# A change to a kernel

A Trainium2 kernel in raw Bass. Each change is traced through the code before it is run; then its result is given, and at the end why.

## The inputs

From the reference program:

~~~python
D_MODEL = 2048
BATCH = 1
SEQ = 256
DEPTH = 2
SSM_WIDTH = D_MODEL // 2
SSM_GROUP = 16
SSM_GROUPS = SSM_WIDTH // SSM_GROUP
SSM_STATE = 64
ATTN_WIDTH = D_MODEL - SSM_WIDTH
HEAD_DIM = 64
ATTN_HEADS = ATTN_WIDTH // (2 * HEAD_DIM)
MIX_WIDTH = SSM_WIDTH + ATTN_WIDTH
IN_WIDTH = 2 * SSM_WIDTH + 4 * ATTN_WIDTH
ROPE_THETA = 10000.0
Q_BLOCK = 128
NORM_EPS = 1e-6
DT_MIN = 1e-3
DT_MAX = 1e-1
DEPTH_2 = 1
CHUNK = 64
PLE_DIM = 256
RW_HEADS = 16
RW_HEAD_DIM = 64
RW_WIDTH = RW_HEADS * RW_HEAD_DIM
RW_DECAY_LORA = 64
RW_A_LORA = 64
RW_GATE_LORA = 160
RW_GN_EPS = 64e-5
RW_COLS = 3 * RW_WIDTH + RW_DECAY_LORA + RW_A_LORA + RW_GATE_LORA
RW_SPLITS = (RW_WIDTH, 2 * RW_WIDTH, 3 * RW_WIDTH, 3 * RW_WIDTH + RW_DECAY_LORA, 3 * RW_WIDTH + RW_DECAY_LORA + RW_A_LORA)
MLA_HEADS = 8
MLA_Q_RANK = 512
MLA_KV_RANK = 512
MLA_NOPE = 128
MLA_ROPE = 64
MLA_V = 128
MLA_COLS = MLA_Q_RANK + MLA_KV_RANK + MLA_ROPE
ROPE_BASE = 10000.0
GATE_COLS = 2 * D_MODEL
D_FF = 5632
def setup_inputs(seed=0):
    out = dict(first_inputs(seed))
    for name, value in second_inputs(seed + 1).items():
        if name != "x":
            out[name + "_2"] = value
    return out
def setup_inputs(seed=0):
    import zlib
    import numpy as np
    out = dict(_drawn_inputs(seed))
    spreads = {}
    factors = {'norm_g': 6.398,
     'ssm_a_re': 64.0,
     'ssm_a_im': 58.544,
     'ssm_b_re': 64.0,
     'ssm_b_im': 64.0,
     'ssm_c_re': 64.0,
     'ssm_c_im': 64.0,
     'ssm_log_step': 64.0,
     'b_glu': 8.0,
     'lam_q1': 3.916,
     'lam_k1': 8.0,
     'lam_q2': 8.0,
     'sub_g': 8.0,
     'rw_w2_2': 28.853,
     'rw_lnx_w_2': 32.752,
     'rw_lnx_b_2': 34.368,
     'mla_q_norm_2': 8.0,
     'mla_kv_norm_2': 8.0,
     'post_mix_norm_2': 3.713,
     'pre_ffn_norm_2': 3.775,
     'conv_b_2': 3.839,
     'post_ffn_norm_2': 18.195,
     'ple_norm_2': 23.62,
     'rw_k_k_2': 3.755,
     'rw_k_a_2': 2.902,
     'rw_r_k_2': 2.995}
    for name, (base, spread) in spreads.items():
        noise = np.random.default_rng([zlib.crc32(name.encode()), seed]).standard_normal(out[name].shape)
        drawn = base * np.exp(spread * noise) if base else spread * noise
        out[name] = __import__('jax').numpy.asarray(drawn.astype(out[name].dtype))
    for name, factor in factors.items():
        out[name] = (out[name] * factor).astype(out[name].dtype)
    return out
~~~

## The kernel

This version passes the check below. Parts that the changes do not touch are left out, as marked.

~~~python
import math
from contextlib import ExitStack
import numpy as np
import concourse.bass as bass
from concourse import mybir
F32 = mybir.dt.float32
FR = mybir.dt.float32r
I32 = mybir.dt.int32
ALU = mybir.AluOpType
ACT = mybir.ActivationFunctionType
AX = mybir.AxisListType.X
MUL, ADD, SUB, MAX, MIN = ALU.mult, ALU.add, ALU.subtract, ALU.max, ALU.min
# ... lines 13 to 20 left out
for _n, _c in PARAMS:
# ... lines 22 to 29 left out
CCOL = {}
NCON = 0
for _n, _c in CONSTS:
    CCOL[_n] = NCON
# ... lines 34 to 76 left out
    put("quad", np.broadcast_to(p[:, None] % 32 == 0, (128, 3)))
    put("nsgn", np.where(top, -1, 1))
    put("cm", np.broadcast_to(np.arange(32) > 0, (128, 32)))
    return c
NR = 3
# ... lines 82 to 88 stand in the diff
    def __init__(self, at):
        self.at = at
    def alloc(self, n):
        assert not self.at < N1 < self.at + n
        self.at += n
        assert self.at <= N1 + N2, self.at
        return self.at - n
_c = Cursor(0)
RING = _c.alloc(NR * UNIT)
X = _c.alloc(4096)
PAR = _c.alloc(NPAR)
CON = _c.alloc(NCON)
COS = _c.alloc(256)
SIN = _c.alloc(256)
MODC = _c.alloc(96)
GP = _c.alloc(16)
RS = _c.alloc(256)
RS2 = _c.alloc(256)
LAM = _c.alloc(4)
CA = _c.alloc(16)
TMP = _c.alloc(1024)
BASE = _c.at
ACC = _c.alloc(1024)
IM, QR, QI, R8, ARE, AIM, STP, RE, TH, T1, T2, CO, SI, EM1 = (_c.alloc(64) for _ in range(14))
P1, P2, PK = (_c.alloc(576) for _ in range(3))
BC0, BB = _c.alloc(512), _c.alloc(128)
CC1, VV, VX1, WI1, TM, KS = (_c.alloc(n) for n in (576, 512, 512, 512, 576, 960))
CT1 = _c.alloc(512)
# ... lines 117 to 122 stand in the diff
GB, FREE = _c.alloc(512), _c.alloc(512)
KB, VB, PQ = VT_, VT_ + 512, VT_ + 1024
XT, YT, SN = BB, SI, QR
GPM = CA
RSH = CON + CCOL["spare"]
SETS = ((CC1, VX1, WI1, CT1, CT1 + 128, CT1 + 256, CT1 + 384), (PK, FREE, WI2, ARE, ARE + 128, ARE + 256, ARE + 384))
_c = Cursor(BASE)
AR, BK, Y, G = (_c.alloc(n) for n in (4096, 4096, 2048, 2048))
KPE, KPZ, LO, GD, GD2 = (_c.alloc(256) for _ in range(5))
PL, OMM, OKA, W0H = (_c.alloc(n) for n in (64, 27, 8, 16))
TMPS = _c.at
DD, OO, MRB, DT, MRK, EE, D2, D2T = (_c.alloc(512) for _ in range(8))
Q0T, QTT, BTM = (_c.alloc(n) for n in (768, 768, 1024))
BT, KTT, KE, VTK = (_c.alloc(256) for _ in range(4))
_c = Cursor(TMPS)
LD, CU, AA, KK, RT1, RT2, LW = (_c.alloc(n) for n in (256, 256, 256, 256, 256, 256, 384))
ST_ = DD
QN, QP, KN, VV2 = AR, AR + 2048, BK, BK + 2048
CQ = TMPS + 1536
MPR, MPT, MSM, MNM = TMPS + 1024, TMPS + 1408, TMPS + 1792, TMPS + 1800
GT = TMPS
MO = BK
_c = Cursor(BASE)
FO, FT, EM, PP = (_c.alloc(n) for n in (4096, 1536, 4096, 512))
# ... lines 147 to 149 left out
class Mem:
    def __init__(self, nc, ctx):
        self.ar = ctx.enter_context(nc.sbuf_tensor("arena", [128, N1], F32))
        self.fr = ctx.enter_context(nc.sbuf_tensor("rounded", [128, NF], FR))
        with nc.sbuf_tensor("upper", [128, N2], F32) as up:
# ... lines 155 to 157 left out
        self.scr_u = nc.dram_tensor("scr_u", (2, 1024, 256), F32).ap()
        self.scr_y = nc.dram_tensor("scr_y", (2, 1024, 256), F32).ap()
# ... lines 160 to 171 left out
    def V(self, off, *dims, p0=0, np_=128):
        t, n, o = (self.ar, N1, off) if off < N1 else (self.up, N2, off - N1)
        return bass.AP(tensor=t, offset=p0 * n + o, ap=[[n, np_]] + self.steps(dims))
    def R(self, off, *dims, np_=128):
        t, n, o = (self.fr, NF, off) if off < NF else (self.upr, N2, off - NF)
        return bass.AP(tensor=t, offset=o, ap=[[n, np_]] + self.steps(dims))
    def B(self, bank, off, *dims, p0=0, np_=128):
        return bass.AP(tensor=self.ps, offset=p0 * 4096 + bank * 512 + off, ap=[[4096, np_]] + self.steps(dims))
    def par(self, name, j=0, np_=128, p0=0):
        return self.V(PAR + PCOL[name] + j, 1, np_=np_, p0=p0)
    def con(self, name, n=None, j=0, np_=128, p0=0):
        return self.V(CON + CCOL[name] + j, n or dict(CONSTS)[name], np_=np_, p0=p0)
# ... lines 184 to 225 left out
        self.o, self.name, self.l, self.n, self.bank, self.before = o, name, l, n, bank, before
        self.kind = "xf" if (name, l) == ("w_outm", 1) else kind_of(name, n)
        self.slots = {}
class Timeline:
# ... lines 230 to 234 left out
        self.bgs = []
# ... lines 236 to 238 left out
        self.marks = set()
# ... lines 240 to 260 left out
    def add(self, *beat):
        self.beats.append(beat)
# ... lines 263 to 301 left out
        before, self.bank_user[b] = self.bank_user.get(b), user
# ... lines 303 to 317 left out
    def drain(self, *gens):
        while any(g in self.bgs for g in gens):
            self.bg()
# ... lines 321 to 344 left out
    def stream(self, name, l, u0, n0, nt, nk, per=8, late=None):
        held = []
        for blk in range(nt * nk):
            at = blk
            if (name, u0) in PAIRS and 8 <= blk < 24:
                at = blk + 8 if blk < 16 else blk - 8
# ... lines 351 to 382 left out
    def modulation(self, l, cols, banks):
        for n, j in enumerate(cols):
            b = banks[n % len(banks)]
            for q in range(4):
                while self.paced and len(self.order) == self.raw_at:
                    yield "wait"
# ... lines 389 to 397 left out
                if q == 2 and n and len(banks) > 1:
                    self.add("modend", l, cols[n - 1], banks[(n - 1) % 2])
                    self.marks.add(("mod", l, cols[n - 1]))
                yield "unit"
            if len(banks) == 1 or j == cols[-1]:
                self.add("modend", l, j, b)
# ... lines 404 to 420 stand in the diff
            if b % 2 and b < 15:
                both.append(self.s5_phases(l, b // 2 + 1))
            while both:
                for g in list(both):
# ... lines 425 to 441 stand in the diff
        self.add("s5_phase", l, p)
        for _ in range(4):
            yield
        self.add("s5_sine", l, p)
        yield
    def load_u8(self, l):
        for half in range(2):
            while ("w_in", l, 3 + 4 * half) not in self.marks:
                yield
            for _ in range(3 + 4 * half):
# ... lines 452 to 510 left out
    def run(self):
# ... lines 512 to 515 left out
        g5 = self.s5(0)
# ... lines 517 to 522 left out
        parts = 0
        for n, _ in enumerate(first):
# ... lines 525 to 541 left out
        gm = g_mod()
        self.paced = True
        for l in range(2):
            if l:
                self.paced = False
                self.drain(gm)
                self.banks = [0, 1, 2, 7]
                self.rms(("x", 0), ("w_outm", 0, 15))
                self.ready("w_in", 48)
                self.add("recip", ("x", 0))
                for i in range(4):
                    self.add("gp", 1, i)
# ... lines 554 to 560 stand in the diff
            ga = self.attention(l)
            self.bgs.append(ga)
            self.mod_rest = 8
            self.stream("w_in", l, 48 * l + 8, 8, 40, 16, per=2)
            while l == 0 and ("mod", 0, 11) not in self.marks:
# ... lines 566 to 577 stand in the diff
            if l:
                self.add("pos2")
            self.stream("w_outm", l, 8 * l, 0, 16, 8, per=4)
        self.ready("w_in2", 0)
        gf = self.final()
        def late():
            self.add("rms2")
            self.add("rw_zero")
            self.bgs.append(gf)
        self.stream("w_in2", 0, 0, 0, 28, 16, late=late)
        self.drain(gf)
# ... lines 589 to 593 left out
        self.drain(gr)
# ... lines 595 to 604 left out
        gm = self.mla()
        self.bgs.append(gm)
        self.stream("w_brw", 0, 0, 0, 16, 8, per=1)
        self.drain(gm)
# ... lines 609 to 665 left out
    def then_inc(self, sem, *keys):
        p = self.port
        p.signals.count(sem, 1, p.name, *keys)
        p.n[sem] = p.n.get(sem, 0) + 1
        p.newest, self.told = (sem, p.n[sem]), True
        if self.ins is not None:
            self.ins.then_inc(p.signals.sems[sem], 1)
class Port:
# ... lines 674 to 677 left out
    def wait_ge(self, sem, key):
        if self.e is not None:
            self.wait_value(sem, self.signals.value[sem, key])
# ... lines 681 to 684 left out
    def begin(self):
# ... lines 686 to 693 left out
    def dma(self, out, in_, sem, key):
        self.signals.count(sem, 16, self.name, key)
        if self.e is not None:
            self.e.dma_start(out, in_).then_inc(self.signals.sems[sem], 16)
    def tt(self, o, a, b, op):
        self.begin()
        return self.put(self.e and self.e.tensor_tensor(o, a, b, op))
    def ts(self, o, a, s1, s2, o1, o2=None):
        self.begin()
        if s2 is None:
            return self.put(self.e and self.e.tensor_scalar(o, a, s1, None, o1))
        return self.put(self.e and self.e.tensor_scalar(o, a, s1, s2, o1, o2))
    def stt(self, o, a, s, b, o1, o2):
        self.begin()
        return self.put(self.e and self.e.scalar_tensor_tensor(out=o, in0=a, scalar=s, in1=b, op0=o1, op1=o2))
# ... lines 709 to 723 left out
    def act(self, o, a, f, bias=None, scale=1.0, accum=None):
        self.begin()
        kw = {} if accum is None else {"accum_out": accum}
        if f != ACT.Copy:
            kw["bias"] = self.m.con("zero", np_=o.ap[0][1], p0=o.offset // o.ap[0][0]) if bias is None else bias
        return self.put(self.e and self.e.activation(o, a, f, scale=scale, **kw))
# ... lines 730 to 767 left out
def parted(m, tag, j):
# ... lines 769 to 778 left out
    src, to = (UT, U8) if tag[0] == "ys" else (QT, KT)
    return (m.up_tile(to, j), m.up_tile(src, j)), src + 256 * j, (tag[0], tag[1], j)
U4 = [(hd, hf) for hd in range(2) for hf in range(2)]
def tensor_program(pe, m, tl, D):
    V, R, B, con = m.V, m.R, m.B, m.con
# ... lines 784 to 842 left out
        for i, at in enumerate((RS, RS2)):
# ... lines 844 to 849 left out
    def s5_prep(l, b, i):
# ... lines 851 to 897 left out
    def att(l, h, i):
# ... lines 899 to 930 left out
    def rw(i, s, slot):
        Rf, Kf, Vf = AR + 512 * i + 256, BK + 512 * i + 256, Y + 256 * i
        Af, Bf = AR + 512 * i, BK + 512 * i
        def half(base, hd, hf, *dims):
# ... lines 935 to 1049 left out
    def rw_post(i, s):
# ... lines 1051 to 1056 left out
        if s < 2:
            src = Y + 512 * i if s == 0 else MRB
# ... lines 1059 to 1097 left out
    play = dict(mm=mm, ev=ev, mod=mod, modend=modend, sq=sq, rms=rms, rms2=rms2, rmsf=rmsf, lam=lam, s5_prep=s5_prep, s5_run=s5_run, att=att,
# ... lines 1099 to 1107 left out
def scalar_program(act, m, tl, D):
    V, R, B, con, par = m.V, m.R, m.B, m.con, m.par
    def begin():
# ... lines 1111 to 1116 left out
        act.act(V(BASE, 16), V(PAR + PCOL["c"], 16), ACT.Tanh, bias=V(LAM, 1), scale=0.5).then_inc("mod_act", "silu")
        act.wait_ge("l_con", 0)
        act.wait_ge("l_par", 0)
    def hi(p):
        u, src = half_at(tl, p)
        act.wait_ge(f"ring{tl.place[u]}", u)
        if p >= NS:
            act.wait_ge("mm", ("half", p - NS))
        act.act(R(p % NS * 2 * HALF, HALF), V(src, HALF), ACT.Copy).then_inc("w_hi", p)
# ... lines 1126 to 1132 left out
    def sq(tag, k):
        act.wait_ge("l_x", 0)
        act.act(V(UT + 256 * k, 256), V(X + 256 * k, 256), ACT.Square).then_inc("norm_act", ("sq", tag, k))
    def rms(tag, total):
        act.wait_ge("norm_pe", tag)
        act.act(V(RS, 256), B(3, 0, 256), ACT.Sqrt, bias=con("eps"), scale=1.0 / 2048).then_inc("norm_act", ("sqrt", tag))
    def rms2():
        act.wait_ge("norm_pe", "h2")
        act.act(V(RSH, 256), B(3, 0, 256), ACT.Sqrt, bias=V(LAM, 1), scale=1.0 / 2048)
        act.act(V(RS, 256), B(3, 256, 256), ACT.Sqrt, bias=con("eps"), scale=1.0 / 2048).then_inc("norm_act", ("sqrt", "h2"))
    def h(l, k):
# ... lines 1144 to 1147 left out
        act.act(hi, V(UT + 256 * k, 256), ACT.Identity, bias=V(MODC + 48 * l + k, 1)).then_inc("h_act", (l, k))
    def hf(k):
        act.wait_ge("x_dve", ("mo", k // 4))
        act.wait_ge("mm", ("out", tl.out_of["w_out2", 0, 15].o))
        act.act(m.HT(k)[0], V(X + 256 * k, 256), ACT.Copy, scale=par("pre_ffn", k)).then_inc("h_act", ("f", k))
    def sqf(g):
        act.act(V(AR + 1024 * g, 1024), V(X + 1024 * g, 1024), ACT.Square).then_inc("norm_act", ("sqf", g))
    def rmsf():
        act.wait_ge("norm_pe", "hf")
        act.act(V(RS, 256), B(3, 0, 256), ACT.Sqrt, bias=con("eps"), scale=1.0 / 2048).then_inc("norm_act", ("sqrt", "hf"))
# ... lines 1158 to 1171 left out
    def part(tag, j):
        to, src, key = parted(m, tag, j)
# ... lines 1174 to 1183 left out
        elif tag == "p":
            act.wait_ge("l_p", 0)
        elif tag[0] == "ys":
            act.wait_ge("s5_dve", ("out", tag[1], j))
# ... lines 1188 to 1194 stand in the diff
        if i == 2:
            act.wait_ge("s5_dve", ("arg", l))
            act.act(V(PK, 576), V(PK, 576), ACT.Exp).then_inc("s5_act", ("pk", l))
            act.act(V(EM1, 64), V(RE, 64), ACT.Tanh, scale=0.5).then_inc("s5_act", ("tanh", l))
        if i in (4, 5):
            act.wait_ge("s5_dve", ("p", l, i - 4))
            at = (P1, P2)[i - 4]
            act.act(V(at, 576), V(at, 576), ACT.Sin).then_inc("s5_act", ("p", l, i - 4))
        if i == 6:
            for j, at in enumerate((CO, SI, T2)):
                act.wait_ge("s5_dve", ("trig", l, j))
                act.act(V(at, 64), V(at, 64), ACT.Sin).then_inc("s5_act", ("trig", l, j))
    def s5_prep(l, b, i):
        CC, VX, WI, CT, NST, ST, D0 = SETS[b % 2]
        if i == 5:
            act.wait_ge("s5_pe", ("vx", l, b))
            act.act(V(VX, 512), B(4, 0, 512), ACT.Copy).then_inc("s5_act", ("vx", l, b))
        if i == 7:
# ... lines 1213 to 1215 left out
            act.act(V(KS + 112, (240, 4), (1, 128), np_=16), B(4, 0, 4, 128, np_=16), ACT.Copy).then_inc("s5_act", ("ks", l, b))
    def s5_sine(l, p):
        both = lambda at: V(at, (CT1 - ARE, 2), (1, 128))
        act.wait_ge("s5_dve", ("ph", l, p))
        act.act(both(ARE), both(ARE), ACT.Sin, bias=con("hpi"), scale=-1.0)
        act.act(both(ARE + 128), both(ARE + 256), ACT.Sin, scale=con("nsgn"))
        act.act(both(ARE + 256), both(ARE + 256), ACT.Sin, scale=con("sgn")).then_inc("s5_act", ("ph", l, p))
    def s5_run(l, b, i):
        for at, pe_key, to, src, key in ((1, "x", XT, 0, "xt"), (5, "y", YT, 128, "yt"), (7, "yu", U8 + 128 * b, 0, "y")):
# ... lines 1225 to 1235 stand in the diff
            for mp in range(2):
                for qb in range(2):
                    n = 2 * mp + qb
                    p = V(APR + 384 * mp + 128 * qb, 128 * (qb + 1))
# ... lines 1240 to 1259 left out
    def rw_first():
        act.wait_ge("ev_dve", ("ev", tl.out_of["w_in2", 0, 26].o))
        act.act(V(LO, 256, np_=64), V(LO, 256, np_=64), ACT.Tanh)
        act.act(V(GD, 256), V(GD, 256), ACT.Tanh, scale=0.5)
        act.act(V(GD2, 256, np_=32), V(GD2, 256, np_=32), ACT.Tanh, scale=0.5).then_inc("rw_act", "lora")
    def rw(i, s, slot):
        if s == 1:
            act.wait_ge("rw_pe", ("d", i))
            act.act(V(LD, 256), B(3, 0, 256), ACT.Tanh, bias=V(W0H + i, 1), scale=0.5)
            act.act(V(AA, 256), B(4, 0, 256), ACT.Tanh, bias=V(W0H + 8 + i, 1), scale=0.5).then_inc("rw_act", ("ld", i))
# ... lines 1270 to 1295 left out
        if s == 8:
            act.wait_ge("rw_pe", ("s5", i))
# ... lines 1298 to 1307 left out
    def rw_post(i, s):
        if s == 2:
            act.wait_ge("rw_pe", ("var", i))
            act.act(V(DT, 512), B(4, 0, 512), ACT.Sqrt, bias=con("gneps"), scale=1.0 / 64).then_inc("rw_act", ("std", i))
# ... lines 1312 to 1331 left out
    def ev(t, ph):
# ... lines 1333 to 1375 left out
        elif t.kind == "xf" and ph == 1:
# ... lines 1377 to 1379 left out
            act.act(V(tile_ready(act, t.slots[1]), 256), x, ACT.Square, scale=par("final_g", n)).then_inc("sq_act", key)
# ... lines 1381 to 1400 left out
        elif t.kind in ("up0", "up1"):
            j, part = n // 2, n % 2
            if ph == 1:
                act.wait_ge("ev_rs", key)
                if j:
                    act.wait_ge("f_dve", ("gf"[part], j - 1))
                act.act(V(FT + 256 * part, 256), V(TMP + 256 * t.slots[0][0], 256), ACT.Identity, bias=par("conv_b", j + 44 * part),
                        scale=V(PAR + PCOL["conv_w"] + j + 44 * part + 176, 1)).then_inc("ev_act", key)
            if part == 0 and ph == 2:
                act.wait_ge("f_dve", ("q", j))
                act.act(V(FT + 512, 256), V(FT + 512, 256), ACT.Tanh).then_inc("f_act", ("t", j))
# ... lines 1412 to 1420 left out
        elif t.kind == "d1" and ph == 1:
            square(t, FO + 256 * n, "ev_dve")
            act.act(V(FO + 256 * n, 256), V(FO + 256 * n, 256), ACT.Copy, scale=par("post_ffn", n)).then_inc("g_act", key)
        elif t.kind == "pg" and ph == 2:
            square(t, EM + 256 * n, "em_dve")
            act.act(V(EM + 256 * n, 256), V(EM + 256 * n, 256), ACT.Copy, scale=par("ple_norm", n)).then_inc("g_act", key)
    play = dict(begin=begin, hi=hi, modrow=modrow, sq=sq, rms=rms, rms2=rms2, rmsf=rmsf, h=h, hf=hf, sqf=sqf, xs=xs, lam=lam, tables=tables, part=part,
                s5_setup=s5_setup, s5_prep=s5_prep, s5_sine=s5_sine, s5_run=s5_run, s5_out=s5_out, att=att, rw_first=rw_first, rw=rw,
                rw_post=rw_post, cq=cq, mla=mla, ev=ev)
    for beat, *of in tl.beats:
        if beat in play:
            play[beat](*of)
    act.begin()
def rw_place(n):
    return (AR + 512 * n + 256 if n < 8 else BK + 512 * (n - 8) + 256 if n < 16 else Y + 256 * (n - 16) if n < 24
            else (LO, GD, GD2)[n - 24])
# ... lines 1437 to 1459 stand in the diff
        dve.tt(lo, src, hi.bitcast(F32), SUB).then_inc("rhs", key)
    def begin():
        dve.memset(V(LAM, 1), 0.0).then_inc("mod_dve", "zero")
        dve.wait_ge("mod_act", "silu")
        dve.ts(V(BASE, 16), V(BASE, 16), 0.5, 0.5, MUL, ADD)
# ... lines 1465 to 1467 left out
    def lo(p):
        u, src = half_at(tl, p)
        dve.wait_ge("w_hi", p)
        off = p % NS * 2 * HALF
        dve.tt(R(off + HALF, HALF), V(src, HALF), R(off, HALF).bitcast(F32), SUB).then_inc("w_lo", p)
# ... lines 1473 to 1479 left out
    def rms2():
        dve.wait_ge("sum_pool", ("ev", tl.out_of["w_outm", 1, 15].o))
        dve.stt(V(RS, 256), V(RS2, 256), 1e-6, V(RS, 256), MUL, ADD).then_inc("norm_dve", "mixed")
# ... lines 1483 to 1487 left out
        dve.tt(V(QT, 2, np_=64), V(PAR + PCOL["lam"], 2, np_=64), V(PAR + PCOL["lam"] + 2, 2, np_=64), MUL)
# ... lines 1489 to 1496 left out
    def tables(which, i):
# ... lines 1498 to 1503 left out
        sin_arg(V(COS, 256), V(t + 256, 256), V(t + 512, 256), 0.25, con("hpi")).then_inc("table_dve", (which, 0))
        sin_arg(V(SIN, 256), V(t + 256, 256), V(t + 512, 256), 0.0, con("zero")).then_inc("table_dve", (which, 1))
# ... lines 1506 to 1508 left out
    def h(l, k):
# ... lines 1510 to 1512 left out
        for j in ([k] if k % 4 == 0 and l == 0 or k == 0 else []) + ([k + 1] if k < last else []):
            dve.stt(V(UT + 256 * j, 256), V(X + 256 * j, 256), V(GP + j, 1), V(RS, 256), MUL, MUL).then_inc("h_dve", (l, j))
        dve.wait_ge("h_act", (l, k))
        dve.stt(lo, t, V(MODC + 48 * l + k, 1), hi.bitcast(F32), ADD, SUB).then_inc("rhs", ("h", l, k))
    def hf(k):
        hi, lo = m.HT(k)
        dve.wait_ge("h_act", ("f", k))
        dve.stt(lo, V(X + 256 * k, 256), par("pre_ffn", k), hi.bitcast(F32), MUL, SUB).then_inc("rhs", ("hf", k))
    def xs(g):
        hi, lo = m.HT4(g)
        dve.wait_ge("part_act", ("xs", g))
        dve.tt(lo, V(X + 1024 * g, 1024), hi.bitcast(F32), SUB).then_inc("rhs", ("xs", g))
    def fin(k):
        x = V(X + 256 * k, 256)
        dve.stt(x, x, V(PAR + PCOL["final_g"] + k, 1), V(RS, 256), MUL, MUL).then_inc("x_dve", ("fin", k))
# ... lines 1528 to 1560 stand in the diff
            dve.stt(V(CO, 64), V(T2, 64), -2.0, V(CO, 64), MUL, ADD)
            dve.stt(V(SI, 64), V(EM1, 64), 1.0, V(SI, 64), ADD, MUL)
            dve.tt(V(T1, 64), V(ARE, 64), V(ARE, 64), MUL)
# ... lines 1564 to 1569 stand in the diff
            dve.tt(V(QR, 64), V(QR, 64), V(T1, 64), MUL)
            dve.tt(V(QI, 64), V(SI, 64), V(ARE, 64), MUL)
# ... lines 1572 to 1583 stand in the diff
        CC, VX, WI, CT, NST, ST, D0 = SETS[b % 2]
        g0 = 4 * b
        BC = BC0 + 256 * (b % 2)
        def pw(base, n):
# ... lines 1588 to 1590 left out
        if i == 0:
            dve.wait_ge(f"l_bc{b % 2}", (l, b))
            dve.ts(V(BC + 128, 128), V(BC + 128, 128), con("sgn"), None, MUL)
# ... lines 1594 to 1598 left out
        if i == 2:
            dve.tt(V(VV, 512), V(VV, 512), V(TM, 512), ADD).then_inc("s5_dve", ("vv", l, b))
# ... lines 1601 to 1603 left out
        if i == 3:
            dve.tt(V(TM, 4, 9, 16), pw(P2, 9), ch(BC + 192, 9), MUL)
            dve.tt(V(CC, 576), V(CC, 576), V(TM, 576), ADD).then_inc("s5_dve", ("cc", l, b))
    def s5_phase(l, p):
        gap, first = CT1 - ARE, 8 * p + 4
        both = lambda at: V(at, (gap, 2), (1, 128))
        turns = lambda a: V(a + first, (-4, 2), (1, 4), (0, 32))
# ... lines 1611 to 1615 left out
        dve.stt(both(ARE), both(ARE + 256), -1.0, both(ARE + 256), MUL, MAX).then_inc("s5_dve", ("ph", l, p))
    def s5_run(l, b, i):
        CC, VX, WI, CT, NST, ST, D0 = SETS[b % 2]
        if i == 3:
            two = lambda a: V(a, (0, 2), (1, 128))
            dve.wait_ge("s5_pe", ("xs", l, b))
            dve.wait_ge("s5_act", ("ph", l, b // 2))
            dve.tt(V(ZZ, 2, 128), B(3, 256, 2, 128), two(CT), MUL)
            dve.tt(V(ZY, 2, 128), B(3, 256, 2, 128), V(NST, 2, 128), MUL)
            dve.tt(V(ZZ, 2, 128), V(ZZ, 2, 128), V(ZY + 128, (-128, 2), (1, 128)), ADD)
            for at in (0, 128):
                dve.scan(V(ZY + at, 128), V(D0, 128), V(ZZ + at, 128))
            dve.tt(V(ZZ, 2, 128), V(ZY, 2, 128), V(CT, (ST - CT, 2), (1, 128)), MUL)
            if b:
# ... lines 1630 to 1650 stand in the diff
                dve.wait_ge("att_pe", ("s", l, h, mp))
            dve.tt(V(APR, (384, 2), (256, 2), (1, 128)), B(5, 0, (512, 2), (256, 2), (1, 128)),
                   V(CON + CCOL["caus"], (0, 2), (0, 2), (1, 128)), ADD)
            dve.copy(V(APR + 128, (384, 2), (1, 128)), B(5, 128, (512, 2), (1, 128)))
        if i == 2:
            for qb in range(2):
                dve.red(V(ANM + qb, (2, 2)), V(APR + 128 * qb, (384, 2), (1, 128 * (qb + 1))), MAX)
            dve.ts(V(ANM + 4, 4), V(ANM, 4), -64 ** -0.5, None, MUL).then_inc("att_dve", ("nm", l, h))
        if i == 4:
            dve.wait_ge("att_act", ("p", l, h))
            dve.recip(V(ASM + 4, 4), V(ASM, 4))
            dve.ts(V(ASM + 6, 2), V(ASM + 6, 2), V(LAM + l, 1), None, MUL).then_inc("att_dve", ("r", l, h))
        if i == 6:
            dve.wait_ge("att_act", ("w", l, h))
            dve.stt(V(APR, 128), V(APR, 128), V(ASM + 4, 1), V(APR + 384, 128), MUL, SUB)
            dve.stt(V(APR + 128, 256), V(APR + 128, 256), V(ASM + 5, 1), V(APR + 512, 256), MUL,
                    SUB).then_inc("att_dve", ("w", l, h))
        if i == 14:
            dve.wait_ge("att_pe", ("yt", l, h))
            dve.wait_ge("l_z", ("att", l, h))
            dve.stt(V(QT + 256 * h, 256), B(6, 0, 256), V(LAM + 2 + l, 1), V(GB, 256), MUL, MUL).then_inc("att_dve", ("y", l, h))
    def glu_first(l):
# ... lines 1673 to 1675 left out
        dve.ts(V(GP, 8), V(PAR + PCOL["b_glu"] + l * 16 + 8, 8), 0.5, None, MUL).then_inc("glu_dve", ("gp", l))
# ... lines 1677 to 1681 left out
        dve.memset(V(KPZ, 256, np_=64), 0.0).then_inc("rw_dve", "init")
    def rw_first():
        dve.wait_ge("rw_act", "lora")
        dve.ts(V(GD, 256), V(GD, 256), 0.5, 0.5, MUL, ADD)
        dve.ts(V(GD2, 256, np_=32), V(GD2, 256, np_=32), 0.5, 0.5, MUL, ADD).then_inc("rw_dve", "gd")
    def rw(i, s, slot):
# ... lines 1688 to 1699 left out
        if s == 2:
# ... lines 1701 to 1704 left out
            dve.stt(V(RT2, 256), V(Rf, 256), par("r_k", i), V(Kf, 256), MUL, MUL).then_inc("rw_dve", ("rk", i))
# ... lines 1706 to 1712 left out
        if s == 3:
            dve.tt(V(LD, 256), V(CU, 256), V(LD, 256), SUB).then_inc("rw_dve", ("ld2", i))
# ... lines 1715 to 1788 left out
    def cq(g):
# ... lines 1790 to 1792 left out
        for k in range(4):
            src = V(CQ + 1024 * g + 256 * k, 256)
# ... lines 1795 to 1812 left out
    def post(tag, g):
        src, stream, sem = {"mo": (MO, "w_out2", "ev_act"), "fo": (FO, "w_down1", "g_act"), "em": (EM, "w_pg", "g_act")}[tag]
# ... lines 1815 to 1823 left out
    def ev(t, ph):
# ... lines 1825 to 1827 left out
        if t.kind in ("rw", "kpe", "cq", "gate", "up0", "up1") and ph == 0:
            np_ = 32 if t.kind == "rw" and n == 26 else 128
            at = tile_ready(dve, t.slots[0])
# ... lines 1831 to 1864 left out
        elif t.kind in ("xa", "xo", "xf"):
# ... lines 1866 to 1871 left out
            if ph == 2 and t.kind == "xf":
                hi, lo = m.HT(n)
                dve.wait_ge("h_act", (2, n))
                dve.stt(lo, x, V(GPM + n, 1), hi.bitcast(F32), MUL, SUB).then_inc("rhs", ("h", 2, n))
        elif t.kind == "rw" and ph == 2:
# ... lines 1877 to 1879 left out
            dve.stt(o, V(TMP + 256 * t.slots[0][0], 255, np_=np_), par("mu", n, np_=np_), o, MUL, ADD).then_inc("ev_dve", key)
        elif t.kind == "cq" and ph == 2:
            add_square(t, (n - 28) % 4 == 0, (RS, RS2)[(n - 28) // 4])
        elif t.kind in ("brw", "bmla"):
            g = n if t.kind == "brw" else 16 + n
            gt, mx = V(GT + 256 * (g % 4), 256), V(mix_tile(n), 256)
            if ph == 0:
                dve.wait_ge("mm", ("out", t.o))
                dve.wait_ge(f"l_gt{g % 4}", g)
                if t.kind == "brw":
                    dve.stt(mx, gt, 1.0, pv, ADD, MUL).then_inc("ev_dve", key)
                else:
                    dve.stt(gt, gt, 1.0, pv, ADD, MUL).then_inc("ev_dve", key)
# ... lines 1893 to 1897 left out
        elif t.kind in ("up0", "up1") and ph == 2:
            j, part = n // 2, n % 2
            w, o = PAR + PCOL["conv_w"] + j + 44 * part, FT + 256 * part
            dve.wait_ge("ev_act", key)
            at = TMP + 256 * t.slots[0][0]
            dve.stt(V(o + 1, 255), V(at, 255), V(w + 88, 1), V(o + 1, 255), MUL, ADD)
            dve.stt(V(o + 2, 254), V(at, 254), V(w, 1), V(o + 2, 254), MUL, ADD).then_inc("ev_dve", key)
# ... lines 1905 to 1909 left out
            else:
                f = V(FT + 768 + 256 * (j % 2), 256)
                dve.stt(f, V(FT + 512, 256), 0.5, V(o, 256), MUL, MUL).then_inc("f_dve", ("f", j))
        elif t.kind == "up0" and ph == 3:
            q = V(FT + 512, 256)
            dve.wait_ge("f_act", ("t", n // 2))
            dve.stt(q, q, 1.0, V(FT, 256), ADD, MUL).then_inc("f_dve", ("g", n // 2))
        elif t.kind == "up1" and ph == 4:
# ... lines 1918 to 1920 left out
            dve.tt(lo, V(FT + 768 + 256 * (j % 2), 256), hi.bitcast(F32), SUB).then_inc("rhs", ("ft", j))
# ... lines 1922 to 1929 left out
        elif t.kind == "pg":
            x = V(EM + 256 * n, 256)
            if ph == 1:
                dve.wait_ge("ev_act", key)
                dve.stt(x, s, 1.0, x, ADD, MUL).then_inc("em_dve", key)
            if ph == 3:
                add_square(t, n == 0, RS2)
    play = dict(begin=begin, lo=lo, modend=modend, recip=recip, rms2=rms2, lam=lam, tables=tables, gp=gp, h=h, hf=hf, xs=xs, fin=fin, part=part,
                s5_setup=s5_setup, s5_prep=s5_prep, s5_phase=s5_phase, s5_run=s5_run, s5_out=s5_out, att=att, glu_first=glu_first,
                rw_zero=rw_zero, rw_first=rw_first, rw=rw, rw_seq=rw_seq, rw_post=rw_post, cq=cq, mla=mla, post=post, ev=ev)
    for beat, *of in tl.beats:
        if beat in play:
            play[beat](*of)
    dve.begin()
def gpsimd_program(pool, m, tl, D):
    V = m.V
    def pos2():
        pool.wait_ge("mm", ("out", tl.out_of["w_glu", 1, 15].o))
        pool.dma(V(G, 256).bitcast(I32), D["pos2"], "l_pos", 2)
    def begin():
# ... lines 1950 to 1956 stand in the diff
            pool.dma(V(ARE, 192), D["ssm_a"][l], "l_s5", l)
    def bc(l, b):
        pool.dma(V(BC0 + 256 * (b % 2), 256), D["ssm_bc"][l * 16 + b], f"l_bc{b % 2}", (l, b))
    def s5_first(l):
        if l:
            pool.wait_ge("s5_dve", ("set", l))
        for b in range(2):
            bc(l, b)
    def s5_prep(l, b, i):
        WI = SETS[b % 2][2]
        if i == 3 and b < 14:
            pool.wait_ge("s5_dve", ("cc", l, b))
            bc(l, b + 2)
        if i == 7:
            pool.wait_ge("s5_act", ("ks", l, b))
            if b >= 2:
# ... lines 1973 to 1986 stand in the diff
            pool.wait_ge(f"sl{t.slots[0][0]}", ("ev", t.o))
            if h:
                pool.wait_ge("att_dve", ("y", l, h - 1))
            elif l:
                pool.wait_ge("glu_dve", ("y", 0, 7))
            pool.dma(V(GB, 256), m.scr_z[l, 8 + h], "l_z", ("att", l, h))
        if i == 11:
            pool.wait_ge("att_act", ("ss", l, h))
            pool.ts(V(ASS, 2), V(ASS, 2), 1e-6, None, ADD).then_inc("att_pool", ("sum", l, h))
            pool.wait_ge("att_pool", ("sum", l, h))
            pool.tt(V(ASS + 2, 2), V(ASS, 2), V(AMH, 2), ALU.pow).then_inc("att_pool", ("rs", l, h))
    def rw_first():
# ... lines 1999 to 2008 left out
    def extras(i):
        b, g = (DD, OO) if i % 2 == 0 else (MRK, EE)
        for place, at, sem in ((b, 40, f"l_bo{i % 2}"), (g, 32, f"l_gg{i % 2}")):
            for n in range(2):
                pool.wait_ge(*spilled[at + 2 * i + n])
            pool.dma(V(place, 2, 256), m.scr_g[at + 2 * i:at + 2 * i + 2].rearrange("n p t -> p n t"), sem, i)
# ... lines 2015 to 2081 left out
        elif t.kind == "brw":
            gate(n)
        elif t.kind == "bmla" and ph == 0:
            gate(16 + n)
# ... lines 2086 to 2092 stand in the diff
            play[beat](*of)
def sync_program(sp, m, tl, D, out):
    V = m.V
    def fetch(u):
# ... lines 2097 to 2100 left out
        elif v >= 0:
            p = next(p for p, x in enumerate(tl.part) if x == (v, 1))
            sp.wait_ge("w_lo", p)
        sp.dma(V(ring_at(tl, u), UNIT), D["w_down" if name[:6] == "w_down" else name][i], f"ring{tl.place[u]}", u)
    def s5_u8(l, half):
        for j in range(4 * half, 4 * half + 4):
            sp.wait_ge(f"u{j}", l)
        for q in range(8):
            src = bass.AP(tensor=m.scr_u.tensor, offset=m.scr_u.offset + l * 262144 + half * 131072 + (7 - q) * 32,
# ... lines 2110 to 2115 left out
    play = dict(fetch=fetch, s5_u8=s5_u8, post=post)
# ... lines 2117 to 2120 left out
def build_program(nc, D, out):
# ... lines 2122 to 2124 left out
    with ExitStack() as ctx:
# ... lines 2126 to 2136 left out
        with nc.Block() as block:
            @block.sync
            def _(e):
                sync_program(port("sp", e), m, tl, D, out)
            @block.tensor
            def _(e):
                tensor_program(port("pe", e), m, tl, D)
            @block.scalar
            def _(e):
                scalar_program(port("act", e), m, tl, D)
            @block.vector
            def _(e):
                vector_program(port("dve", e), m, tl, D)
            @block.gpsimd
            def _(e):
# ... lines 2152 to 2164 left out
def arrange(i):
# ... lines 2166 to 2174 left out
    src = {
# ... lines 2176 to 2239 left out
~~~

## The check

Each version is built for the chip and then run in the instruction-level simulator with its race detector on. The run must end, and the outputs must be finite and agree with the reference within bounds. A version can fail by a data race, a semaphore race, a deadlock, NaN or inf, wrong values, a read of memory that it has not written, or a refusal by the build. The simulator fills memory that was never written with NaN and refuses most reads of bytes that still belong to an earlier tile.

## Change 1, to the kernel above

~~~diff
--- before.py
+++ after.py
@@ -82,7 +82,7 @@
 UNIT = 2048
 NS = 4
 HALF = 1024
-N1, N2 = 25348, 11264
+N1, N2 = 25348, 11472
 NF = NS * 2 * HALF + 2 * 4096
 HS = NS * 2 * HALF
 class Cursor:
@@ -117,6 +117,7 @@
 ZZ, ZY = _c.alloc(256), _c.alloc(256)
 WI2 = _c.alloc(512)
 APR = _c.alloc(768)
+GS = N1 + 11216
 APT, ASM, ANM, ASS, AMH = ACC + 512, ACC + 896, ACC + 904, ACC + 912, ACC + 916
 _c = Cursor(N1)
 UT, U8, QT, KT, VT_ = (_c.alloc(2048) for _ in range(5))
@@ -404,17 +405,21 @@
                 self.marks.add(("mod", l, j))
                 yield "end"
     def s5(self, l):
-        for i in range(8):
-            self.add("s5_setup", l, i)
-            yield
-            if l:
-                yield
+        for i, parts in enumerate((1, 2, 1, 4, 3, 2, 1, 5)):
+            for part in range(parts):
+                self.add("s5_setup", l, i, part)
+                if l or part == parts - 1:
+                    yield
+                if l:
+                    yield
         self.add("s5_first", l)
         for x in self.s5_prepare(l, 0):
             yield
         for x in self.s5_phases(l, 0):
             yield
         while ("u8", l, 0) not in self.marks:
+            yield
+        for _ in range(6):
             yield
         for b in range(16):
             both = [self.s5_follow(l, b)] + ([self.s5_prepare(l, b + 1)] if b < 15 else [])
@@ -425,17 +430,27 @@
                     if next(g, self) is self:
                         both.remove(g)
                 yield
-        self.add("s5_y", l)
-        for _ in range(20):
-            yield
-        for j in range(9):
-            self.add("s5_out", l, j)
-            yield
-            yield
-            if j:
-                self.add("part", ("ys", l), j - 1)
-            yield
-            yield
+            self.marks.add(("s5", l, b))
+    def s5_back(self, l):
+        for half in range(2):
+            while ("s5", l, 8 * half + 7) not in self.marks:
+                yield
+            self.add("s5_y", l, half)
+            for _ in range(14):
+                yield
+            self.add("s5_yr", l, half)
+            for _ in range(8):
+                yield
+            for j in range(4 * half, 4 * half + 4):
+                self.add("s5_out", l, j, 0)
+                for _ in range(3):
+                    yield
+                self.add("s5_out", l, j, 1)
+                for _ in range(2):
+                    yield
+                self.add("part", ("ys", l), j)
+                for _ in range(3):
+                    yield
     def s5_phases(self, l, p):
         for _ in range(10 if p else 0):
             yield
@@ -554,7 +569,8 @@
                 for k in range(16):
                     self.add("h", l, k)
             else:
-                self.bgs += [g5, gm]
+                gy = self.s5_back(0)
+                self.bgs += [g5, gy, gm]
             self.bgs.append(self.load_u8(l))
             self.mod_rest = 4
             self.stream("w_in", l, 48 * l, 0, 8, 16, per=4)
@@ -566,12 +582,12 @@
                 self.bg()
             self.drain(ga)
             self.stream("w_outa", l, 8 * l, 0, 16, 8, per=2)
-            self.drain(g5)
+            self.drain(g5, gy)
             self.add("glu_first", l)
             self.mod_rest = 2
             if l == 0:
-                g5 = self.s5(1)
-                self.bgs.append(g5)
+                g5, gy = self.s5(1), self.s5_back(1)
+                self.bgs += [g5, gy]
             self.mod_rest = 4
             self.stream("w_glu", l, 8 * l, 0, 16, 8, per=4)
             self.mod_rest = 4
@@ -1188,7 +1204,9 @@
         elif tag[0] == "att":
             act.wait_ge("att_dve", ("y", tag[1], j))
         act.act(to[0], V(src, 256), ACT.Copy).then_inc("part_act", key)
-    def s5_setup(l, i):
+    def s5_setup(l, i, part):
+        if part:
+            return
         if i == 0:
             act.wait_ge("l_s5", l)
             act.act(V(STP, 64), V(STP, 64), ACT.Exp).then_inc("s5_act", ("step", l))
@@ -1225,11 +1243,10 @@
             if i == at:
                 act.wait_ge("s5_pe", (pe_key, l, b))
                 act.act(V(to, 128), B(3, src, 128), ACT.Copy).then_inc("s5_act", (key, l, b))
-    def s5_out(l, j):
-        if j < 8:
-            s = TM + 256 * (j % 2)
+    def s5_out(l, j, part):
+        if part == 0:
             act.wait_ge("s5_dve", ("gelu", l, j))
-            act.act(V(s, 256), V(s, 256), ACT.Tanh).then_inc("s5_act", ("gelu", l, j))
+            act.act(V(GS, 256), V(GS, 256), ACT.Tanh).then_inc("s5_act", ("gelu", l, j))
     def att(l, h, i):
         if i == 3:
             act.wait_ge("att_dve", ("nm", l, h))
@@ -1437,23 +1454,29 @@
 PI_LO = 3.1415925
 def vector_program(dve, m, tl, D):
     V, R, B, con, par = m.V, m.R, m.B, m.con, m.par
-    def reduce_angle(o, th, k, turns):
+    def turns_of(k, th, turns):
         if isinstance(turns, float) and turns == 0.0:
             dve.ts(k, th, 1.0 / (2 * math.pi), 12582912.0, MUL, ADD)
         else:
             dve.ts(k, th, 1.0 / (2 * math.pi), turns, MUL, ADD)
             dve.ts(k, k, 12582912.0, None, ADD)
         dve.ts(k, k, -12582912.0, None, ADD)
+    def turned(o, th, k):
         c1 = 6.28125
         c2 = float(np.float32(np.round((2 * math.pi - c1) * 2 ** 20) / 2 ** 20))
         c3 = 2 * math.pi - c1 - c2
         dve.stt(o, k, -c1, th, MUL, ADD)
         dve.stt(o, k, -c2, o, MUL, ADD)
         return dve.stt(o, k, -c3, o, MUL, ADD)
+    def bounded(o, rad):
+        dve.ts(o, o, rad, PI_LO, ADD, MIN)
+        return dve.ts(o, o, -PI_LO, None, MAX)
+    def reduce_angle(o, th, k, turns):
+        turns_of(k, th, turns)
+        return turned(o, th, k)
     def sin_arg(o, th, k, turns, rad):
         reduce_angle(o, th, k, turns)
-        dve.ts(o, o, rad, PI_LO, ADD, MIN)
-        return dve.ts(o, o, -PI_LO, None, MAX)
+        return bounded(o, rad)
     def low(dst, src, key):
         dve.wait_ge("part_act", key)
         hi, lo = dst
@@ -1528,33 +1551,44 @@
     def part(tag, j):
         to, src, key = parted(m, tag, j)
         low(to, V(src, 256), key)
-    def s5_setup(l, i):
-        if i == 1:
+    def s5_setup(l, i, part):
+        if i == 1 and part == 0:
             dve.wait_ge("s5_act", ("step", l))
             dve.tt(V(RE, 64), V(ARE, 64), V(STP, 64), MUL)
             dve.tt(V(TH, 64), V(AIM, 64), V(STP, 64), MUL)
             reduce_angle(V(IM, 64), V(TH, 64), V(T1, 64), 0.0)
+        if i == 1 and part == 1:
             dve.tt(V(TM, 64, 9), V(IM, (1, 64), (0, 9)), V(CON + CCOL["kk9"], (0, 64), (1, 9)), MUL)
             dve.tt(V(PK, 64, 9), V(RE, (1, 64), (0, 9)), V(CON + CCOL["kk9"], (0, 64), (1, 9)), MUL).then_inc("s5_dve", ("arg", l))
-        if i == 3:
+        if i == 3 and part == 0:
             dve.wait_ge("s5_act", ("pk", l))
             dve.copy(V(R8, 64), V(PK + 8, (9, 64)))
             dve.wait_ge("s5_act", ("tanh", l))
             dve.ts(V(T1, 64), V(EM1, 64), -1.0, 1.0, MUL, ADD)
             dve.recip(V(T1, 64), V(T1, 64))
             dve.stt(V(EM1, 64), V(EM1, 64), 2.0, V(T1, 64), MUL, MUL)
-            sin_arg(V(P1, 576), V(TM, 576), V(CC1, 576), con("ph1"), con("ph1r")).then_inc("s5_dve", ("p", l, 0))
-        if i == 4:
-            sin_arg(V(P2, 576), V(TM, 576), V(CC1, 576), con("ph2"), con("ph2r")).then_inc("s5_dve", ("p", l, 1))
-        if i == 5:
+        if i == 3 and part == 1:
+            turns_of(V(CC1, 576), V(TM, 576), con("ph1"))
+        if i == 3 and part == 2:
+            turned(V(P1, 576), V(TM, 576), V(CC1, 576))
+        if i == 3 and part == 3:
+            bounded(V(P1, 576), con("ph1r")).then_inc("s5_dve", ("p", l, 0))
+        if i == 4 and part == 0:
+            turns_of(V(CC1, 576), V(TM, 576), con("ph2"))
+        if i == 4 and part == 1:
+            turned(V(P2, 576), V(TM, 576), V(CC1, 576))
+        if i == 4 and part == 2:
+            bounded(V(P2, 576), con("ph2r")).then_inc("s5_dve", ("p", l, 1))
+        if i == 5 and part == 0:
             sin_arg(V(CO, 64), V(IM, 64), V(T1, 64), 0.25, con("hpi")).then_inc("s5_dve", ("trig", l, 0))
+        if i == 5 and part == 1:
             sin_arg(V(SI, 64), V(IM, 64), V(T1, 64), 0.0, con("zero")).then_inc("s5_dve", ("trig", l, 1))
             dve.ts(V(T2, 64), V(IM, 64), 0.5, None, MUL).then_inc("s5_dve", ("trig", l, 2))
         if i == 6:
             dve.wait_ge("s5_act", ("p", l, 1))
             dve.tt(V(P1, 576), V(P1, 576), V(PK, 576), MUL)
             dve.tt(V(P2, 576), V(P2, 576), V(PK, 576), MUL)
-        if i == 7:
+        if i == 7 and part == 0:
             dve.wait_ge("s5_act", ("trig", l, 2))
             dve.tt(V(T2, 64), V(T2, 64), V(T2, 64), MUL)
             dve.tt(V(CO, 64), V(CO, 64), V(EM1, 64), MUL)
@@ -1564,6 +1598,7 @@
             dve.tt(V(T2, 64), V(AIM, 64), V(AIM, 64), MUL)
             dve.tt(V(T1, 64), V(T1, 64), V(T2, 64), ADD)
             dve.recip(V(T1, 64), V(T1, 64))
+        if i == 7 and part == 1:
             dve.tt(V(QR, 64), V(CO, 64), V(ARE, 64), MUL)
             dve.tt(V(T2, 64), V(SI, 64), V(AIM, 64), MUL)
             dve.tt(V(QR, 64), V(QR, 64), V(T2, 64), ADD)
@@ -1572,12 +1607,15 @@
             dve.tt(V(T2, 64), V(CO, 64), V(AIM, 64), MUL)
             dve.tt(V(QI, 64), V(QI, 64), V(T2, 64), SUB)
             dve.tt(V(QI, 64), V(QI, 64), V(T1, 64), MUL)
+        if i == 7 and part in (2, 3):
             p1, p2 = V(P1, (9, 64), (1, 8)), V(P2, (9, 64), (1, 8))
             qr, qi = V(QR, (1, 64), (0, 8)), V(QI, (1, 64), (0, 8))
-            for j, (one, two, op) in enumerate(((p1, p2, ADD), (p2, p1, SUB))):
-                dve.tt(V(PQ + 512 * j, 64, 8), one, qr, MUL)
-                dve.tt(V(TM, 64, 8), two, qi, MUL)
-                dve.tt(V(PQ + 512 * j, 512), V(PQ + 512 * j, 512), V(TM, 512), op)
+            one, two, op = ((p1, p2, ADD), (p2, p1, SUB))[part - 2]
+            at = PQ + 512 * (part - 2)
+            dve.tt(V(at, 64, 8), one, qr, MUL)
+            dve.tt(V(TM, 64, 8), two, qi, MUL)
+            dve.tt(V(at, 512), V(at, 512), V(TM, 512), op)
+        if i == 7 and part == 4:
             dve.memset(V(KS, 960, np_=16), 0.0)
             dve.memset(V(SN, 128), 0.0).then_inc("s5_dve", ("set", l))
     def s5_prep(l, b, i):
@@ -1630,21 +1668,17 @@
                 dve.wait_ge("s5_pe", ("y", l, b - 1))
             dve.tt(V(SN + 1, (32, 4), (1, 31)), V(ZZ, (32, 4), (1, 31)), V(ZZ + 128, (32, 4), (1, 31)),
                    SUB).then_inc("s5_dve", ("sn", l, b))
-    def s5_out(l, j):
-        if j:
-            i = j - 1
-            s, y = V(TM + 256 * (i % 2), 256), V(U8 + 256 * i, 256)
-        if j < 8:
-            if j == 0:
-                dve.wait_ge("s5_yt", l)
-            yj, sj = V(U8 + 256 * j, 256), V(TM + 256 * (j % 2), 256)
-            dve.stt(yj, V(UT + 256 * j, 256), par("ssm_d", l * 8 + j), yj, MUL, ADD)
+    def s5_out(l, j, part):
+        yj, sj, uj = V(U8 + 256 * j, 256), V(GS, 256), V(UT + 256 * j, 256)
+        if part == 0:
+            dve.wait_ge("s5_yt", (l, j // 4))
+            dve.stt(yj, uj, par("ssm_d", l * 8 + j), yj, MUL, ADD)
             dve.tt(sj, yj, yj, MUL)
             dve.ts(sj, sj, 0.044715 * GELU_C, GELU_C, MUL, ADD)
             dve.tt(sj, sj, yj, MUL).then_inc("s5_dve", ("gelu", l, j))
-        if j:
-            dve.wait_ge("s5_act", ("gelu", l, i))
-            dve.stt(V(UT + 256 * i, 256), s, 1.0, y, ADD, MUL).then_inc("s5_dve", ("out", l, i))
+        else:
+            dve.wait_ge("s5_act", ("gelu", l, j))
+            dve.stt(uj, sj, 1.0, yj, ADD, MUL).then_inc("s5_dve", ("out", l, j))
     def att(l, h, i):
         if i == 1:
             for mp in range(2):
@@ -1950,7 +1984,7 @@
         pool.dma(V(QT + 8, 256).bitcast(I32), D["pos1"], "l_pos", 1)
         pool.memset(V(AMH, 2), -0.5).then_inc("att_pool", "half")
         pool.wait_ge("att_pool", "half")
-    def s5_setup(l, i):
+    def s5_setup(l, i, part):
         if i == 0:
             if l:
                 pool.wait_ge("s5_dve", ("out", 0, 7))
@@ -1973,14 +2007,16 @@
                 pool.wait_ge("s5_pe", ("y", l, b - 2))
             for q in range(8):
                 pool.dma(V(WI, 4, 128, p0=16 * q, np_=16), V(KS + 112 - 112 + 16 * q, (240, 4), (1, 128), np_=16), "s5_wi", (l, b, q))
-    def s5_y(l):
-        pool.wait_ge("s5_act", ("y", l, 15))
+    def s5_y(l, half):
+        pool.wait_ge("s5_act", ("y", l, 8 * half + 7))
         for q in range(8):
-            dst = bass.AP(tensor=m.scr_y.tensor, offset=m.scr_y.offset + l * 262144 + q * 32,
-                          ap=[[256, 16], [4096, 64], [1, 32]])
-            pool.dma(dst, V(U8, 64, 32, p0=16 * q, np_=16), "s5_y8", (l, q))
-        pool.wait_ge("s5_y8", (l, 7))
-        pool.dma(V(U8, 8, 256), m.scr_y[l].rearrange("(j p) t -> p j t", p=128), "s5_yt", l)
+            dst = bass.AP(tensor=m.scr_y.tensor, offset=m.scr_y.offset + l * 262144 + half * 131072 + q * 32,
+                          ap=[[256, 16], [4096, 32], [1, 32]])
+            pool.dma(dst, V(U8 + 1024 * half, 32, 32, p0=16 * q, np_=16), f"s5_y8{half}", (l, q))
+    def s5_yr(l, half):
+        pool.wait_ge(f"s5_y8{half}", (l, 7))
+        src = m.scr_y[l, 512 * half:512 * half + 512].rearrange("(j p) t -> p j t", p=128)
+        pool.dma(V(U8 + 1024 * half, 4, 256), src, "s5_yt", (l, half))
     def att(l, h, i):
         if i == 0:
             t = tl.out_of["w_in", l, 8 + 4 * h + 3]
@@ -2086,7 +2122,7 @@
     for beat, *of in tl.beats:
         if beat == "rw" and of[1] in (1, 2):
             spilled[(32, 40)[of[1] - 1] + of[0]] = (f"sl{of[2][0]}", ("rw", of[0], of[1]))
-    play = dict(begin=begin, pos2=pos2, s5_setup=s5_setup, s5_first=s5_first, s5_prep=s5_prep, s5_y=s5_y, att=att, rw_first=rw_first,
+    play = dict(begin=begin, pos2=pos2, s5_setup=s5_setup, s5_first=s5_first, s5_prep=s5_prep, s5_y=s5_y, s5_yr=s5_yr, att=att, rw_first=rw_first,
                 rw=rw, rw_post=rw_post, cq=cq, sqf=sqf, ff_first=ff_first, ev=ev)
     for beat, *of in tl.beats:
         if beat in play:
~~~

### Trace

1. The hunks in order.
- `N2` goes from 11264 to 11472, which widens the "upper" SBUF tensor by 208 fp32 columns.
- `GS = N1 + 11216` is a new 256-column name in the upper tensor, not taken from a cursor.
- `s5` beats: `s5_setup` gets a `part` index with counts (1, 2, 1, 4, 3, 2, 1, 5). Six yields are added before the batch loop, and a mark `("s5", l, b)` after each batch.
- `s5_back` is new: per half it emits `s5_y`, `s5_yr`, then `s5_out(j, 0)`, `s5_out(j, 1)` and `part`.
- `run` appends `gy` to `bgs` and drains it before `glu_first`.
- ScalarE: `s5_setup` returns for `part` > 0; the tanh in `s5_out` now runs on `GS` instead of `TM`.
- VectorE: `reduce_angle` and `sin_arg` are split, `s5_setup` is distributed over parts, and `s5_out` uses `GS`.
- GpSimd: `s5_y` and `s5_yr` work by half, with semaphores `s5_y80`, `s5_y81` and `s5_yt` keyed `(l, half)`.

2. Space. The printed tensors take N1 + N2 + NF columns, with NF = 4·2·1024 + 8192 = 16384. That gives 25348 + 11472 + 16384 = 53204 fp32, or 212816 bytes per partition. The Trainium skill's SBUF page gives 224 KiB less 16 KiB of DMA scratch, which is about 208 KiB. The total is just below that. `upr` is indexed with `N2` as its row and is taken to lie on the same bytes as the upper tensor; its construction is in lines left out. No refusal follows from the printed sizes.

3. Place of `GS`. The upper cursor runs `UT, U8, QT, KT, VT_` at 2048 each, which is 10240, then `GB, FREE = _c.alloc(512), _c.alloc(512)`. `GB` is at N1+10240 to N1+10752 and `FREE` at N1+10752 to N1+11264. `GS` is at N1+11216 to N1+11472. Its first 48 columns are therefore the last 48 of `FREE`. Is `FREE` live while `GS` is used? The answer needs the users of `FREE`.

4. Users of `FREE`. `SETS[1]` is `(PK, FREE, WI2, ARE, ...)`, and the second entry is `VX`. In ScalarE's `s5_prep`, `act.wait_ge("s5_pe", ("vx", l, b))` is followed by `act.act(V(VX, 512), B(4, 0, 512), ACT.Copy)`. For b odd this writes all 512 columns of `FREE`, the shared 48 included. Its signal `("vx", l, b)` announces a value meant for a later consumer. The consumer's lines are left out, but the write itself already touches the bytes.

5. Can `s5_out` run beside odd batches? `s5_back(l)` half 0 waits only for mark `("s5", l, 7)`. After that it yields 14 times, emits `s5_yr`, yields 8 times, then plays j = 0..3 at 3 + 2 + 3 = 8 yields each. `s5(l)` continues in the same `bgs` list with b = 8..15 and with `s5_prepare(l, b + 1)`, so prep of batches 9, 11, 13 and 15 writes `FREE`. Half 0 spans about 54 yields. Eight batches, each with step indices up to 7, likely span a longer stretch. The exact background rotation is left out, but the split exists to make the two overlap, and nothing holds `s5` back until half 0 ends.

6. Is there an ordering edge that separates the two uses? VectorE writes `sj` with `dve.tt(sj, yj, yj, MUL)` after waiting only on `s5_yt`, which covers the DMA into `U8`. It names no `vx` or `ks` signal. ScalarE then runs Tanh in place and signals `("gelu", l, j)`, and VectorE reads `sj` in part 1. Against this, ScalarE's copy to `VX` for odd b waits on PE `("vx", l, b)`. Through PE, that can order it after VectorE's `("vv", l, b)`, signalled at `i == 2`. VectorE work beaten between that signal and ScalarE's `i == 5` copy has no edge to the copy. In the other direction, VectorE's `s5_run` wait on `("xs", l, b)` may order later VectorE work after PE has finished with `VX`, but that comes only after prep of b. Any `s5_out` beat placed inside a prep window of an odd batch is thus unordered with a full-width write of `FREE`. Even where the engines happen to be ordered, VectorE would replace 48 columns of a live `VX`, or the copy would replace tanh values before part 1 reads them.

7. Does reuse of `GS` from one j to the next add a fault? Part 0 of j+1 follows part 1 of j on VectorE, and the Tanh of j finished before part 1 by its wait. The single buffer is ordered against itself.

8. `U8` by halves. Batch b uses `U8 + 128 * b`, so b = 0..7 fill columns 0..1023, and `U8 + 1024 * half` with 32 groups of 32 columns matches. The DRAM offset `half * 131072` equals 32·4096 and also 512·256, so rows `512 * half` agree. `s5_y` waits for ScalarE `("y", l, 8 * half + 7)`, and ScalarE's earlier copies come before it in program order. `s5_yr` waits on the eighth count of its own half's semaphore, all eight DMAs of that half. The round trip is consistent.

9. `s5_yt` is shared by both halves. Can half 1's DMA meet half 0's wait? In beat order `s5_yr(l, 1)` comes after half 0's `s5_out` beats, but GpSimd takes part in none of those. Its chain goes through ScalarE `("y", l, 15)`. If that ScalarE step follows the Tanh of j = 0, which waits on VectorE after `s5_yt`, half 0's wait is already met. With about 54 yields against eight batches this order is likely; the pacing lines are left out. It is a lesser doubt.

10. `s5_setup` parts. The ScalarE wait `("p", l, 0)` at i = 4 is met by i = 3 part 3, `("p", l, 1)` at i = 5 by i = 4 part 2, and the three `trig` signals come in i = 5 before i = 6. `CC1` holds the turns between `turns_of` and `turned`, with the same engine and order. For i = 7, parts 2 and 3 reproduce the two loop trips, since `PQ + 512 * (part - 2)` gives 0 and 512. ScalarE acts once per i, and GpSimd's i = 0 has one part. The arithmetic is unchanged.

11. `UT` and `part`. `hi` goes to `U8` tile j and `lo` to `UT` tile j, after `("out", l, j)`. Half 0 touches only tiles 0..3, while batches 8..15 use `U8` columns from 1024. No conflict there. For l = 1, GpSimd's wait on `("out", 0, 7)` is still supplied by j = 7.

12. Weighing. The half split, the DRAM layout and the setup parts hold together. The 48-column overlap of `GS` with `FREE` does not: `VX` of odd batches and the gelu scratch occupy the same bytes while the two generators run interleaved, and no wait in the printed `s5_out` separates them. The damage would also give wrong values, but the race detector would meet the unordered accesses first. Forecast: a data race on the upper SBUF tensor during half 0 of `s5_out`. The only escape is a beat spacing that keeps every `s5_out` step out of the odd prep windows, which is improbable over four tiles and two layers.

Verdict before the run: it fails with a data race (chance of passing: 6 in 100).

### Result

The version failed with a data race.

~~~text
RaceCondition: Single-core race (core 0)
WRITE(upper) without proper synchronization with prior op READ(upper) which is PE instruction #2115, but this WRITE is only synchronized with PE instructions through #2087.
Prior Instruction I-3602 :  PE Matmult out=[dt.float32@acc_set+394752:[[4096, 32], [1, 128]]] in=[dt.float32@upper_set+11136:[[11472, 128], [1, 128]], dt.float32@upper_set+3296:[[11472, 128], [1, 32]]] start_tensor_calc=True stop_tensor_calc=True tile_size=(128, 32) tile_position=(0, 96)  update:S[s_s5_pe]++1
Current Instruction I-33921 : DVE TensorTensor wait:S[s_dve_step]>=280 out=[dt.float32@upper_set+11216:[[11472, 128], [1, 256]]] in=[dt.float32@upper_set+2048:[[11472, 128], [1, 256]], dt.float32@upper_set+2048:[[11472, 128], [1, 256]]] op=AluOpType.mult  update:S[s_dve_step]++1
~~~

## Trying a fix

Steps 3 to 6 found it: `upper_set+11216`, 256 wide, is `GS`; the PE read at 11136, 128 wide, is `VX` in `FREE`. Relocation needs quiet columns: `ZZ`, used in print only inside VectorE's `s5_run` `i == 3`, provided both `s5_out` parts are adjacent beats.

~~~diff
--- before.py
+++ after.py
@@ -118,5 +118,5 @@
 WI2 = _c.alloc(512)
 APR = _c.alloc(768)
-GS = N1 + 11216
+GS = ZZ
 APT, ASM, ANM, ASS, AMH = ACC + 512, ACC + 896, ACC + 904, ACC + 912, ACC + 916
 _c = Cursor(N1)
@@ -444,8 +444,6 @@
             for j in range(4 * half, 4 * half + 4):
                 self.add("s5_out", l, j, 0)
-                for _ in range(3):
-                    yield
                 self.add("s5_out", l, j, 1)
-                for _ in range(2):
+                for _ in range(5):
                     yield
                 self.add("part", ("ys", l), j)
~~~

No `s5_run` beat can fall between the two parts, and the gelu signals order ScalarE's tanh between VectorE's write and read of `ZZ`. The eight yields per tile and the sizes stay. Waits still point to earlier beats, so no deadlock is expected. What remains is a likely small risk of a left-out user of `ZZ`, or of the shared `s5_yt` doubt of step 9 now showing. Chance of passing: 80 in 100.

The patched version passed the check.

The run confirms that moving `GS` to `ZZ` with adjacent parts closes the race; it was not run on a chip. This cures the fault. The program gives up the three yields between the parts, so VectorE has no other beat's work between its write of the scratch and its wait for the tanh. Adjacency was not tested alone. `N1, N2 = 25348, 11472` could go back to 11264, since no printed name needs the last 208 columns now; that was not tried and is no part of the cure. A left-out user of `ZZ` stays unchecked by eye.

## Why change 1 failed

The rule is the code's address arithmetic: the upper cursor ends at N1+11264, and a name set by hand has no columns of its own below that end. Sharing columns is sound only while the uses of the two names are ordered and neither overwrites a value that the other still needs. Before the change the gelu scratch lay in `TM`, and `s5_out` began after the loop over all 16 batches.

The Trainium skill's overview page calls unsynced concurrent access to the same memory a real hazard, so a chip could read gelu scratch as `VX` (not run).

The trace in hindsight. The forecast was right. Steps 3 to 5 decided it: the 48 shared columns, `FREE` as `VX` of odd batches, and the overlap of the two generators.

Step 12 is false in "The only escape is a beat spacing that keeps every `s5_out` step out of the odd prep windows". The reported reader is a PE matmul whose other operand is at upper 3296, which is `U8 + 1248`, the last 32 columns of batch 9. Its output is in bank 3 at offset 0, likely the `"x"` product that `s5_run` copies, so `VX` stays live into the run.

Step 6 centred on the ScalarE copy, while the message names the PE read, whose lines are left out. Its "Any `s5_out` beat placed inside a prep window of an odd batch is thus unordered" is too wide, since the Tanh on `GS` and the copy to `VX` both run on ScalarE, where in this kernel each instruction waits for the one before it through `begin`. For the same reason its "has no edge to the copy" is false for VectorE's part 0: the Tanh waits for the gelu signal, and a copy later in ScalarE's order follows it.

Step 5's overlap, a guess on pacing, is confirmed at j = 0 beside batch 9. The shared `s5_yt` of step 9 is unchanged in the patched version, and the check does not object to it.

To carry over. When a change adds a scratch buffer at a hand-computed address, add up the cursor and find every alias of the columns it covers; when it also lets two generators overlap, follow the alias through to its last reader, not only its writer.
